# A change to a kernel

A Trainium2 kernel in raw Bass. Each change is traced through the code before it is run; then its result is given, and at the end why.

## The inputs

From the reference program:

~~~python
D_MODEL = 1024
BATCH = 1
SEQ = 512
DEPTH = 1
CHUNK = 64
N_META = 16
Q_BLOCK = 128
HEAD_DIM = 64
H_SB = 8
H_DIFF = 4
D_SB = H_SB * HEAD_DIM
D_DIFF = H_DIFF * 2 * HEAD_DIM
D_MIX = D_SB + D_DIFF
D_IN = 3 * D_SB + 3 * D_DIFF
N_BUCKETS = 32
MAX_DISTANCE = 128
N_EXPERTS = 32
TOP_K = 4
D_FF = D_MODEL
SWIGLU_ALPHA = 1.702
SWIGLU_LIMIT = 7.0
EXPERT_BLOCK = 128
NORM_EPS = 1e-6
SUBLN_EPS = 1e-5
NEG_BIG = -1e30
kernel_name = "hymba_stickbreak_diffattn_gptoss_moe"
_drawn_inputs = setup_inputs
def setup_inputs(seed: int = 0) -> dict:
    key = jax.random.key(seed)
    ks = jax.random.split(key, 20)
    f32 = jnp.float32
    nrm = lambda k, shape, s: jax.random.normal(k, shape, f32) * s
    return {
        "x": nrm(ks[0], (BATCH, SEQ, D_MODEL), 1.0),
        "meta_tokens": nrm(ks[1], (N_META, D_MODEL), 1.0),
        "rel_bias": nrm(ks[2], (N_BUCKETS, H_DIFF), 0.3),
        "attn_norm": 1.0 + nrm(ks[3], (DEPTH, D_MODEL), 0.02),
        "w_in": nrm(ks[4], (DEPTH, D_MODEL, D_IN), D_MODEL ** -0.5),
        "w_out": nrm(ks[5], (DEPTH, D_MIX, D_MODEL), D_MIX ** -0.5),
        "lambda_q1": nrm(ks[6], (DEPTH, HEAD_DIM), 0.1),
        "lambda_k1": nrm(ks[7], (DEPTH, HEAD_DIM), 0.1),
        "lambda_q2": nrm(ks[8], (DEPTH, HEAD_DIM), 0.1),
        "lambda_k2": nrm(ks[9], (DEPTH, HEAD_DIM), 0.1),
        "subln_gain": 1.0 + nrm(ks[10], (DEPTH, 2 * HEAD_DIM), 0.02),
        "ffn_norm": 1.0 + nrm(ks[11], (DEPTH, D_MODEL), 0.02),
        "w_router": nrm(ks[12], (DEPTH, D_MODEL, N_EXPERTS), D_MODEL ** -0.5),
        "b_router": nrm(ks[13], (DEPTH, N_EXPERTS), 0.01),
        "w1": nrm(ks[14], (DEPTH, N_EXPERTS, D_MODEL, 2 * D_FF), D_MODEL ** -0.5),
        "b1": nrm(ks[15], (DEPTH, N_EXPERTS, 2 * D_FF), 0.01),
        "w2": nrm(ks[16], (DEPTH, N_EXPERTS, D_FF, D_MODEL), D_FF ** -0.5),
        "b2": nrm(ks[17], (DEPTH, N_EXPERTS, D_MODEL), 0.01),
        "final_norm": 1.0 + nrm(ks[18], (D_MODEL,), 0.02),
    }
def setup_inputs(seed=0):
    import zlib
    import numpy as np
    out = dict(_drawn_inputs(seed))
    spreads = {}
    factors = {'lambda_k2': 4.229, 'b1': 8.0, 'b2': 8.0, 'final_norm': 2.905}
    for name, (base, spread) in spreads.items():
        noise = np.random.default_rng([zlib.crc32(name.encode()), seed]).standard_normal(out[name].shape)
        drawn = base * np.exp(spread * noise) if base else spread * noise
        out[name] = __import__('jax').numpy.asarray(drawn.astype(out[name].dtype))
    for name, factor in factors.items():
        out[name] = (out[name] * factor).astype(out[name].dtype)
    return out
~~~

## The kernel

This version passes the check below. Parts that the changes do not touch are left out, as marked.

~~~python
import numpy as np
import concourse.bass as bass
from concourse import mybir
from contextlib import ExitStack
F32 = mybir.dt.float32
BF16 = mybir.dt.bfloat16
I32 = mybir.dt.int32
U32 = mybir.dt.uint32
ACT = mybir.ActivationFunctionType
ALU = mybir.AluOpType
AX = mybir.AxisListType
P = 128
D = 1024
KT = D // P
T = 512
TT = T // P
META = 16
NKEY = META + T
HD = 64
HS, HF = 8, 4
NE, TOPK = 32, 4
SLOTS = 32
Q = P // SLOTS
QD = D // Q
THR = T // SLOTS
AHEAD = 64
MAXBLK = (T * TOPK + NE * (SLOTS - 1)) // SLOTS
NG = MAXBLK + 7
CH = 8192
WID = [META + P * (t + 1) for t in range(TT)]
ZW = sum(WID)
HALVES = ((3, 0), (2, 1))
HW = ZW // 2
ROUNDS = HS
REL0 = NKEY - 1
NREL = 656
NEG, FAR = -1e30, 3e38
# ... lines 38 to 45 stand in the diff
NCT = T_I32 + NG
B_MASK, B_TRI, B_ONE, B_TOK = 0, 128, 256, 384
NCB = 384 + 12
def rel_bucket(rel):
    n = abs(rel)
    b = n if n < 8 else 8 + sum(n >= 8 * 16.0 ** (i / 8) - 1e-6 for i in range(1, 8))
# ... lines 52 to 55 left out
def shape_constants():
    a = np.zeros((P, NCA), np.float32)
    p, c = np.arange(P)[:, None], np.arange(P)[None, :]
    a[:, C_ID:C_ID + P] = p == c
    a[:, C_SLOT:C_SLOT + SLOTS] = 1 + np.arange(SLOTS)
    a[:, C_EXP:C_EXP + 1] = np.where(p < 3 * NE, p % NE, -1)
    ct = np.zeros((P, NCT), np.float32)
    ct[:, T_IE:T_IE + NE] = np.arange(NE)
    ct[:, T_IG:T_IG + NG] = np.arange(NG)
    ct[:, T_THR:T_THR + THR - 1] = SLOTS * np.arange(1, THR)
    ct[:, T_THR + THR - 1] = -1
    ct[:, T_I32:T_I32 + NG] = SLOTS * np.arange(NG)
    ct[:, T_PL:T_PL + NE] = place_of_rank()
    e = np.arange(P) % NE
    a[:, C_CM] = np.where(e < 2, 0, NE)
    a[:, C_CA] = np.where(e < 2, e - 2, e)
# ... lines 72 to 78 stand in the diff
    b[:, B_ONE:B_ONE + P] = 1.0
    for t in range(TT):
        b[:, B_TOK + 3 * t] = np.arange(P)
        b[:, B_TOK + 3 * t + 1] = t
        b[:, B_TOK + 3 * t + 2] = 1.0
    hot = np.zeros((NE, NREL), np.float32)
# ... lines 85 to 94 left out
def build(nc, I, out):
    ctx = ExitStack()
    with ctx:
        def sb(name, shape, dt=F32):
            return ctx.enter_context(nc.sbuf_tensor("sb_" + name, shape, dt))
        def sem(name):
# ... lines 101 to 107 stand in the diff
        def slot(i):
            return arena[:, i * CH:(i + 1) * CH].rearrange("p (h k n) -> p h k n", h=2, k=KT)
        def w1t(par):
            return arena[:, 3 * par * CH:(3 * par + 2) * CH].rearrange("p (k n) -> p k n", k=KT)
        def w2t(par):
            return arena[:, (3 * par + 2) * CH:(3 * par + 3) * CH].rearrange("p (k n) -> p k n", k=KT)
# ... lines 114 to 137 left out
        fgain = arena[:, 0:D]
        fh = arena[:, D:5 * D].rearrange("p (t d) -> p t d", t=TT)
        fsq = arena[:, 5 * D:9 * D].rearrange("p (t d) -> p t d", t=TT)
        fg = arena[:, 9 * D:13 * D].rearrange("p (t d) -> p t d", t=TT)
        wo = slot(2)
        o = 3 * CH
        qs = arena[:, o:o + 4 * T].rearrange("p (f q) -> p f q", f=4)
        o += 4 * T
        qd = arena[:, o:o + 4 * T].rearrange("p (f q) -> p f q", f=4)
        o += 4 * T
# ... lines 148 to 151 left out
        res = arena[:, 4 * CH - TT * D:4 * CH].rearrange("p (t d) -> p t d", t=TT)
        o = 4 * CH
        h = arena[:, o:o + TT * D].rearrange("p (t d) -> p t d", t=TT)
# ... lines 155 to 157 left out
        mixT = arena[:, o:o + HF * T].rearrange("p (k n) -> p k n", k=HF)
        cstage = arena[:, o:o + NCB]
        o += KT * NKEY
        vreg = arena[:, o:o + 5 * D]
        v = vreg.rearrange("p (t d) -> p t d", t=5)
        o += 5 * D
        bias = arena[:, o:o + HF * NKEY].rearrange("p (h c) -> p h c", h=HF)
        bchunk = arena[0:NE, o:o + D]
        mid = arena[0:NE, o + D:o + D + D // 2].bitcast(BF16)
        o += HF * NKEY
        left = arena[:, o:6 * CH]
        gain = vreg[:, 0:D]
        turnd = vreg[:, 2 * D:2 * D + 5 * P].rearrange("p (i n) -> p i n", i=5)
        stage = [vreg[:, D:2 * D], vreg[:, 2 * D:3 * D]]
        stT = [vreg[:, (3 + i) * D:(4 + i) * D].rearrange("p (k n) -> p k n", k=KT) for i in range(2)]
        mx = vreg[0:META, 3 * D:4 * D]
# ... lines 174 to 182 left out
        ntop, tot, rt = (route[:, 512 + i * TT:512 + (i + 1) * TT] for i in range(3))
        g1f, g2f, v8 = route[:, 544:576], route[:, 576:608], route[:, 608:640].rearrange("p (t e) -> p t e", t=TT)
        work = sb("work", [P, 5 * 512])
        def turned(o):
            return work[:, o:o + QD].rearrange("p (k s) -> p k s", k=KT)
        xg = [work[:, 0:QD], work[:, QD:2 * QD]]
# ... lines 189 to 195 stand in the diff
        o += 4 * HD
        identb = work[:, o:o + P // 2].bitcast(BF16)
        o += P // 2
        assert o >= 3 * QD
        ct = work[:, o:o + NCT]
        o += NCT
        cb = work[:, o:o + NCB // 2].bitcast(BF16)
        o += NCB // 2
        msk = work[:, o:o + TT * NE // 2].bitcast(BF16).rearrange("p (t e) -> p t e", t=TT)
        o += TT * NE // 2
        nbrep = work[0:NE, o:o + P // 2].bitcast(BF16)
        o += P // 2
        cmp = work[0:NE, o:o + NG // 2].bitcast(BF16)
        o += NG // 2
        nbt = work[0:NE, o:o + 20]
        nblk = nbt[:, 1 + THR:2 + THR]
        i8u = work[:, o + 20:o + 28].bitcast(U32)
        o += 28
        hot = work[0:NE, o:o + NREL]
# ... lines 215 to 224 left out
        ca = sb("ca", [P, NCA])
        ident = ca[:, C_ID:C_ID + P]
        ball = sb("ball", [P, 3 * D], BF16)
        g6 = sb("g6", [P, TT, NE, 6], BF16)
        osq = sb("osq", [P, P])[:, :]
        acol = sb("acol", [P, KT])
        g6c = sb("g6c", [P, TT, 6], BF16)
        rk = sb("rk", [P, TT, NE])
        slots = sb("slots", [P, TT, P], BF16)
        selb = sb("selb", [P, 2, SLOTS], BF16)
        egf = sb("egf", [P, NG])
        b64 = sb("b64", [P, NG])
        gates = sb("gates", [P, NG])
        sidx = sb("sidx", [P, NG], I32)
        etab = sb("etab", [1, NG], I32)
        btabi = sb("btabi", [1, NE], I32)
        ptab = sb("ptab", [1, NG - 2], I32)
# ... lines 242 to 248 stand in the diff
        nm, nx, ny, eps6, eps5 = sm[:, 29:33], sm[:, 33:34], sm[:, 34:35], sm[:, 35:36], sm[:, 38:39]
        ones1 = sm[:, 39:40]
        nx5, ny5 = sm[:, 40:45], sm[:, 45:50]
        PS = ctx.enter_context(nc.psum_tensor("PS", [P, 8, 512], F32))
        PF = PS[:, :, :].rearrange("p b n -> p (b n)")
        ca_in, cb_in, gain_in, meta_in = sem("ca_in"), sem("cb_in"), sem("gain_in"), sem("meta_in")
        x_in = [sem(f"x_in{t}") for t in range(TT)]
# ... lines 256 to 279 left out
        h_out, xfT_done, xfT_ready = sem("h_out"), sem("xfT_done"), sem("xfT_ready")
# ... lines 281 to 290 left out
        w1_full = [[sem(f"w1_full{par}{c}") for c in range(4)] for par in range(2)]
        w2_full = [[sem(f"w2_full{par}{c}") for c in range(2)] for par in range(2)]
        slots_ready, list_done, list_step, list_ready = (sem("slots_ready"), sem("list_done"),
                                                         sem("list_step"), sem("list_ready"))
        xg_in = [sem("xg_in0"), sem("xg_in1")]
        xT_ready, sel_ready = sem("xT_ready"), sem("sel_ready")
        up_done, y_done = sem("up_done"), sem("y_done")
        w1_read, w2_read = sem("w1_read"), sem("w2_read")
        gat_ready, sig_ready, hid_step, act_ready = sem("gat_ready"), sem("sig_ready"), sem("hid_step"), sem("act_ready")
        actT_ready, y_ready, y_out = sem("actT_ready"), sem("y_ready"), sem("y_out")
# ... lines 301 to 323 left out
        def w1v(e, c):
            return I["w1"][e, c * QD:(c + 1) * QD, :].rearrange("(p j) n -> p j n", j=2)
        def w2v(e, c):
            return I["w2"][e, 2 * c * QD:2 * (c + 1) * QD, :].rearrange("(p j) n -> p j n", j=4)
        def w2d(par, c):
            return w2t(par)[:, 4 * c:4 * c + 4, :]
        def quarters(row):
            return row.rearrange("p (c q m) -> p q c m", c=Q, q=Q)
        def quartered(row):
            return row.rearrange("p (q c m) -> p q c m", c=Q, q=Q)
        @block.sync
        def _(sp):
            sp.dma_start(mx, I["meta_tokens"]).then_inc(meta_in, 16)
            for t in range(TT):
                sp.dma_start(h[:, t, :], I["x"][t * P:(t + 1) * P, :]).then_inc(x_in[t], 16)
# ... lines 339 to 352 left out
            sp.dma_start(bias, bass.AP(btab, REL0 - META - (T - P), [[NREL - 1, P], [P * NREL, HF], [1, NKEY]]))\
# ... lines 354 to 363 left out
            for t in range(TT):
                sp.dma_start(res[:, t, :], I["x"][t * P:(t + 1) * P, :]).then_inc(x_in[t], 16)
# ... lines 366 to 373 left out
            sp.dma_start(gain, I["ffn_row"].to_broadcast([P, D])).then_inc(gain_in, 16)
            sp.wait_ge(oT_done, HF)
            for c in range(2, 4):
                w1_load(0, c)
            sp.wait_ge(half_kept, 2 * TT)
            sp.wait_ge(sc_done, 2 * HF * TT)
            w1_load(1, 0)
# ... lines 381 to 387 stand in the diff
                else:
                    sp.wait_ge(op_done, 2 * TT)
                    sp.dma_start(w2d(0, 0), w2v(0, 0)).then_inc(w2_full[0][0], 16)
# ... lines 391 to 397 stand in the diff
                sp.wait_ge(xf_out[t], 32 if t == TT - 1 else 16)
            sp.wait_ge(tab_ready, 1)
            sp.wait_ge(xT_ready, 2)
            sp.dma_start(w2d(0, 1), w2v(0, 1)).then_inc(w2_full[0][1], 16)
            w1_load(1, 1)
            w1_load(1, 3)
            for c in range(2):
                sp.dma_start(w2d(1, c), w2v(1, c)).then_inc(w2_full[1][c], 16)
            with sp.Fori(1, NE // 2) as i:
                for par in range(2):
                    e = sp.value_load(order[0:1, bass.ds(2 * i + par, 1)], min_val=0, max_val=NE - 1)
                    last = sp.value_load(btabi[0:1, bass.ds(2 * i + (par - 2), 1)], min_val=1, max_val=MAXBLK)
                    for c in range(4):
                        sp.wait_ge(w1_read, 4 * last + c)
                        sp.dma_start(w1t(par)[:, 2 * c:2 * c + 2, :],
                                     I["w1"][bass.ds(e, 1), c * QD:(c + 1) * QD, :]
                                     .rearrange("e (p j) n -> p (e j) n", j=2)).then_inc(w1_full[par][c], 16)
                    for c in range(2):
                        sp.wait_ge(w2_read if c == 0 else y_done, last)
                        sp.dma_start(w2d(par, c),
                                     I["w2"][bass.ds(e, 1), 2 * c * QD:2 * (c + 1) * QD, :]
                                     .rearrange("e (p j) n -> p (e j) n", j=4)).then_inc(w2_full[par][c], 16)
            nb = sp.value_load(btabi[0:1, NE - 1:NE], min_val=1, max_val=MAXBLK)
            sp.wait_ge(up_done, nb)
# ... lines 422 to 428 stand in the diff
            sp.wait_ge(out_out, 16 * TT)
        @block.gpsimd
        def _(pool):
            step = Steps(pool, pool_step)
            pool.dma_start(cstage, I["cb"]).then_inc(cb_in, 16)
            zero = Steps(pool, zeros_ready)
            zero(nc.gpsimd.memset(arena[:, 3 * CH + 8 * T:3 * CH + 8 * T + 2 * ZW], 0.0))
# ... lines 436 to 440 left out
            step(nc.gpsimd.memset(ball[:, :], 0.0))
            low = ball[0:NE, :]
            for c in range(3):
                src = I["b1"][:, c * D:(c + 1) * D] if c < 2 else I["b2"]
                pool.dma_start(bchunk, src).then_inc(bch_in, 16)
                pool.wait_ge(bch_in, 16 * (c + 1))
                cols = slice(c * D, (c + 1) * D)
                step(nc.gpsimd.tensor_copy(low[:, cols], bchunk))
                step(nc.gpsimd.tensor_tensor(bchunk, bchunk, low[:, cols], ALU.subtract))
                step(nc.gpsimd.tensor_copy(mid, bchunk))
                step(nc.gpsimd.tensor_copy(ball[NE:2 * NE, cols], mid))
                step(nc.gpsimd.tensor_tensor(bchunk, bchunk, mid, ALU.subtract))
                step(nc.gpsimd.tensor_copy(ball[2 * NE:3 * NE, cols], bchunk))
# ... lines 454 to 474 left out
            for t in range(2, TT):
# ... lines 476 to 482 left out
                late(nc.gpsimd.tensor_tensor(row, row, part[0], ALU.subtract))
                late(nc.gpsimd.tensor_copy(part[1], row))
                nc.gpsimd.tensor_tensor(part[2], row, part[1], ALU.subtract).then_inc(late_gates, 1)
            def gather(n, b):
                if not (isinstance(n, int) and n == 0):
                    pool.wait_ge(gather_turn, n)
                pool.wait_ge(list_ready, n + 1)
                nc.gpsimd.tensor_tensor(sm[:, 36:37], ones1, ones1, ALU.mult).then_inc(gather_turn, 1)
                pool.indirect_dma_start(out=xg[b], out_offset=None, in_=xfd, in_offset=bass.IndirectOffsetOnAxis(
# ... lines 492 to 501 stand in the diff
            gather(0, 0)
# ... lines 503 to 525 stand in the diff
            pool.wait_ge(y_out, nb * 16)
        @block.scalar
        def _(act):
            step = Steps(act, act_step)
            def rsqrt(src, y, n, eps):
                rows = slice(0, src.shape[0])
                step(nc.scalar.activation(y, src, ACT.Ln, scale=1.0 / n, bias=eps[rows]))
                act.activation(y, y, ACT.Exp, scale=-0.5).then_inc(rinv_ready, 1)
            act.preload_act_table_set("natural_log_exp_and_others")
            act.dma_start(ca[:, :], I["ca"]).then_inc(ca_in, 16)
# ... lines 536 to 540 left out
            for i in range(5):
                rows = META if i == 0 else P
                act.wait_ge(meta_in if i == 0 else x_in[i - 1], 16)
# ... lines 544 to 546 left out
                act.activation(vreg[0:rows, part * D:(part + 1) * D], srcs[i], ACT.Square,
                               accum_out=ss[0:rows, i:i + 1]).then_inc(ss_done, 1)
            act.wait_ge(ss_done, 5)
            rsqrt(ss, rinv, D, eps6)
            act.wait_ge(root_first, 1)
            for i in range(5):
                rows = META if i == 0 else P
                act.activation(turnd[0:rows, i, 0:rows], ident[0:rows, 0:rows], ACT.Copy,
                               scale=rinv[0:rows, i:i + 1]).then_inc(diag_ready, 1)
# ... lines 556 to 645 left out
            def token_root(t):
# ... lines 647 to 649 left out
                act.activation(stage[t % 2], res[:, t, :], ACT.Square, accum_out=ss[:, t:t + 1])\
                    .then_inc(hsq_done, 1)
                act.wait_ge(hsq_done, t + 1)
                rsqrt(ss[:, t:t + 1], rinv[:, t:t + 1], D, eps6)
            def token_scale(t):
                act.wait_ge(root_ready, t + 1)
                act.activation(quartered(stage[t % 2]), quarters(res[:, t, :]), ACT.Copy, scale=rinv[:, t:t + 1])\
# ... lines 657 to 684 left out
            def sigmoid(n, b):
                act.wait_ge(gat_ready, n + 1)
                act.activation(PS[:, 2 + b, 0:QD], gat[b], ACT.Sigmoid, scale=HID_ALPHA).then_inc(sig_ready, 1)
            act.wait_ge(tab_ready, 1)
            nb = act.value_load(btabi[0:1, NE - 1:NE], min_val=1, max_val=MAXBLK)
            sigmoid(0, 0)
            with act.Fori(0, (MAXBLK + 1) // 2) as i:
                for b in range(2):
                    g = 2 * i + b
                    with act.If(g < nb):
                        act.preload_act_table(ACT.Sigmoid)
                        with act.If(g + 1 < nb):
                            sigmoid(g + 1, 1 - b)
                        act.nop()
                    act.nop()
            act.preload_act_table_set("natural_log_exp_and_others")
            for u in (0, 2):
                for t in (u, u + 1):
                    act.wait_ge(x_in[t], 48)
                    act.activation(fsq[:, t, :], fh[:, t, :], ACT.Square, accum_out=ss[:, t:t + 1]).then_inc(fin_sq, 1)
                act.wait_ge(fin_sq, u + 2)
                rsqrt(ss[:, u:u + 2], rinv[:, u:u + 2], D, eps6)
# ... lines 707 to 711 left out
        def _(dve):
# ... lines 713 to 717 left out
            def rsqrt(src, y, n, eps, ready, count):
                rows = slice(0, src.shape[0])
                dve.wait_ge(ready, count)
                step(nc.vector.tensor_scalar(nx[rows], src, 1.0 / n, eps, ALU.mult, ALU.add))
                step(nc.vector.tensor_scalar(ny[rows], y, y, nx[rows], ALU.mult, ALU.mult))
                step(nc.vector.tensor_scalar(ny[rows], ny[rows], -0.5, 1.5, ALU.mult, ALU.add))
                step(nc.vector.tensor_tensor(y, y, ny[rows], ALU.mult))
            def rsqrt_units(src, y, nx, ny, n, eps, ready, count):
                dve.wait_ge(ready, count)
                step(nc.vector.tensor_scalar(nx, src, 1.0 / n, eps, ALU.mult, ALU.add))
                step(nc.vector.tensor_tensor(ny, y, y, ALU.mult))
                step(nc.vector.tensor_tensor(ny, ny, nx, ALU.mult))
                step(nc.vector.tensor_scalar(ny, ny, -0.5, 1.5, ALU.mult, ALU.add))
# ... lines 731 to 742 left out
            for n, i in enumerate((1, 2, 3, 4, 0)):
                dve.wait_ge(tr_done, n + 1)
                s = 2 * (i % 4) if i else 2
                rows, c0 = (P, META + (i - 1) * P) if i else (META, 0)
                for b in range(2):
                    nc.vector.tensor_tensor(nT[:, 4 * b:4 * b + 4, c0:c0 + rows],
                                            PS[:, s + b, :].rearrange("p (k n) -> p k n", k=4)[:, :, 0:rows],
# ... lines 750 to 789 left out
            step(nc.vector.tensor_tensor(nlam, lsum[:, 1:2], lsum[:, 0:1], ALU.subtract))
            step(nc.vector.tensor_scalar(nlam, nlam, -LAMBDA_INIT, None, ALU.add))
# ... lines 792 to 816 left out
            def scores(i):
# ... lines 818 to 827 left out
                if lo:
                    if hh == 0:
                        dve.wait_ge(lo_ready, 1)
                    for s in range(2):
                        nc.vector.tensor_tensor_reduce(
                            scb[c][:, s, 0:lo], losc[:, (s * HF + hh) * META:(s * HF + hh + 1) * META], bt[:, 0:lo],
                            1.0, FAR,
                            ALU.add, ALU.min, nmd[:, c, 2 + s:3 + s]).then_inc(dve_step, 1)
                        step.n += 1
                    dve.wait_ge(dve_step, step.n)
                for s in range(2):
                    nc.vector.tensor_tensor_reduce(
                        scb[c][:, s, lo:w], PS[:, n + s, 0:w - lo], bt[:, lo:w], 1.0,
                        nmd[:, c, 2 + s:3 + s] if lo else FAR,
                        ALU.add, ALU.min, nmd[:, c, s:s + 1]).then_inc(sc_ready, 1)
            def difference(i):
# ... lines 844 to 850 left out
                nc.vector.scalar_tensor_tensor(p0, p1, rid[:, c, 2:3], p0, ALU.mult, ALU.add)\
# ... lines 852 to 862 left out
            def half_rows(m):
                t, n = m % TT, m // TT
                dve.wait_ge(half_done, m + 1)
                dve.wait_ge(x_in[t], 32)
                part = res[:, t, n * 512:(n + 1) * 512]
                nc.vector.tensor_tensor(part, PS[:, 5, :], part, ALU.add).then_inc(half_kept, 1)
# ... lines 869 to 894 left out
            def token_rows(u):
                t, n = u // 2, u % 2
                dve.wait_ge(op_done, u + 1)
                nc.vector.tensor_tensor(res[:, t, n * 512:(n + 1) * 512], PS[:, u % 4, :],
                                        res[:, t, n * 512:(n + 1) * 512], ALU.add).then_inc(h_ready, 1)
            def token_root(t):
                dve.wait_ge(rinv_ready, 2 + t + 1)
                y = rinv[:, t:t + 1]
                step(nc.vector.tensor_scalar(nx, ss[:, t:t + 1], 1.0 / D, 1e-6, ALU.mult, ALU.add))
                step(nc.vector.tensor_scalar(ny, y, y, nx, ALU.mult, ALU.mult))
                step(nc.vector.tensor_scalar(ny, ny, -0.5, 1.5, ALU.mult, ALU.add))
                nc.vector.tensor_tensor(y, y, ny, ALU.mult).then_inc(root_ready, 1)
                dve.wait_ge(root_ready, t + 1)
            def choose(t):
# ... lines 909 to 912 left out
                nc.vector.scalar_tensor_tensor(row, PS[:, 6 + t % 2, 0:NE], rinv[:, t:t + 1], br,
                                               ALU.mult, ALU.add).then_inc(lg_read, 1)
# ... lines 915 to 921 left out
                step(nc.vector.tensor_reduce(gr[:, t, :], oh.rearrange("p k e -> p e k"), AX.X, ALU.add))
                nc.vector.tensor_copy(msk[:, t, :], gr[:, t, :]).then_inc(msk_ready, 1)
            def weigh(t):
# ... lines 925 to 931 left out
                step(nc.vector.tensor_tensor(g2f, g1f, part[0], ALU.subtract))
                step(nc.vector.tensor_copy(part[1], g2f))
                step(nc.vector.tensor_tensor(part[2], g2f, part[1], ALU.subtract))
            step(nc.vector.memset(onesf, 1.0))
            step(nc.vector.tensor_copy(nb2[:, 1:2], onesb[0:NE, 0:1]))
            step(nc.vector.tensor_scalar(erep, onesb[0:NE, :], ca[0:NE, C_EXP:C_EXP + 1], None, ALU.mult))
            step(nc.vector.tensor_copy(ee[:, 0:1], ca[0:NE, C_EXP:C_EXP + 1]))
# ... lines 939 to 963 left out
            for q in range(Q):
                nc.vector.scalar_tensor_tensor(quartered(stage[1])[:, q], quarters(res[:, 3, :])[:, q], rinv[:, 3:4],
# ... lines 966 to 973 left out
            step(nc.vector.tensor_scalar(code, nblk, ca[0:NE, C_CM:C_CM + 1], ca[0:NE, C_CA:C_CA + 1],
                                         ALU.mult, ALU.add))
            nc.vector.tensor_scalar(keyd, ident[0:NE, 0:NE], code, None, ALU.mult).then_inc(code_ready, 1)
            step(nc.vector.tensor_scalar(nbrep, cb[0:NE, B_ONE:B_ONE + P], nblk, float(SLOTS), ALU.mult, ALU.mult))
# ... lines 978 to 984 left out
            def slot_places(e, start):
                for t in range(TT):
                    nc.vector.tensor_scalar(slots[:, t, :].rearrange("p (q s) -> p q s", s=SLOTS),
                                            ca[:, C_SLOT:C_SLOT + SLOTS].unsqueeze(1).to_broadcast([P, Q, SLOTS]),
                                            start, rk[:, t, bass.ds(e, 1)], ALU.add, ALU.is_equal)\
                        .then_inc(slots_ready, 1)
                nc.vector.tensor_copy(g6c[:, :, :], g6[:, :, bass.ds(e, 1), :].rearrange("p t e c -> p t (e c)"))\
                    .then_inc(slots_ready, 1)
            def slot_list(n):
                e = dve.value_load(etab[0:1, n:n + 1] if isinstance(n, int) else etab[0:1, bass.ds(n, 1)],
                                   min_val=0, max_val=NE - 1)
                dve.wait_ge(list_done, n)
                slot_places(e, b64[:, bass.ds(n, 1)])
            def slot_rows(n, b, r):
                if not (isinstance(r, int) and r == 0):
# ... lines 1000 to 1018 stand in the diff
                                                1.0, msk, ALU.add, ALU.mult))
            dve.wait_ge(g6_ready, TT)
            dve.wait_ge(late_gates, 2)
            slot_places(0, 0.0)
            step(nc.vector.tensor_scalar(at, ie0, place, None, ALU.is_equal))
            dve.wait_ge(places_done, 1)
            nc.vector.tensor_scalar(later, PS[0:NE, 7, 0:NE], place, None, ALU.is_ge).then_inc(nb_ready, 1)
            step(nc.vector.memset(c6[:, :], 0.0))
# ... lines 1027 to 1030 left out
            step(nc.vector.tensor_tensor(ends[:, 1:2], ends[:, 0:1], nblk, ALU.subtract))
            step(nc.vector.tensor_scalar(cin, ct[0:NE, T_IG:T_IG + NG], ends[:, 1:2], None, ALU.is_ge))
            step(nc.vector.tensor_copy(ee[:, 1:2], ends[:, 0:1]))
            nc.vector.tensor_tensor(cin, cin, cmp, ALU.subtract).then_inc(cmp_ready, 1)
# ... lines 1035 to 1037 left out
            step(nc.vector.tensor_tensor(b64[:, :], ct[:, T_I32:T_I32 + NG], PS[:, 5, 128:128 + NG], ALU.subtract))
            step(nc.vector.tensor_copy(prow, PS[0:1, 5, 0:NG]))
            slot_list(1)
            step(nc.vector.scalar_tensor_tensor(ptab[:, :], prow[:, 2:NG], float(AHEAD), prow[:, 0:NG - 2],
                                                ALU.mult, ALU.add))
            step(nc.vector.tensor_copy(order[:, :], PS[0:1, 4, NE:2 * NE]))
            step(nc.vector.tensor_copy(btabi[:, :], PS[0:1, 4, 0:NE]))
            nc.vector.memset(nx, 0.0).then_inc(tab_ready, 1)
            def selector(n, b):
                nc.vector.tensor_scalar(selb[:, b, :], ca[:, C_EXP:C_EXP + 1].to_broadcast([P, SLOTS]),
                                        egf[:, bass.ds(n, 1)], None, ALU.is_equal).then_inc(sel_ready, 1)
            def turn_rows(b, r):
                dve.wait_ge(xg_in[b], r * 16 + 16)
# ... lines 1051 to 1056 stand in the diff
            def hidden(n, b, r):
# ... lines 1058 to 1065 stand in the diff
                nc.vector.scalar_tensor_tensor(gat[b], lin, 1.0, gat[b], ALU.add, ALU.mult).then_inc(act_ready, 1)
# ... lines 1067 to 1087 stand in the diff
                for b in range(2):
                    g = 2 * i + b
# ... lines 1090 to 1104 stand in the diff
            for u in (0, 2):
                for t in (u, u + 1):
                    dve.wait_ge(x_in[t], 48)
                    nc.vector.tensor_tensor(fg[:, t, :], fh[:, t, :], fgain, ALU.mult).then_inc(fin_gain, 1)
            for u in (0, 2):
                rsqrt_units(ss[:, u:u + 2], rinv[:, u:u + 2], nx5[:, u:u + 2], ny5[:, u:u + 2], D, 1e-6,
# ... lines 1111 to 1116 left out
        def _(pe):
            mm = nc.tensor.matmul
            pe.wait_ge(consts_ready, 2)
            pe.wait_ge(hot_in, 32)
            for b in range(2):
                mm(PS[0:HF, b, 0:328], rs[0:NE, 0:HF], hot[:, b * 328:(b + 1) * 328],
                   start=True, stop=True).then_inc(brow_mm, 1)
            for i in (1, 2, 3, 4, 0):
                rows = META if i == 0 else P
                pe.wait_ge(meta_in if i == 0 else x_in[i - 1], 16)
# ... lines 1127 to 1132 left out
                for k in range(KT):
                    last = nc.tensor.transpose(PS[:, s + k // 4, (k % 4) * P:(k % 4) * P + rows],
                                               raw[0:rows, k * P:(k + 1) * P], ident[0:rows, 0:rows])
                last.then_inc(tr_done, 1)
            pe.wait_ge(nT_ready, 10)
            def root_rows():
                pe.wait_ge(ones_ready, 1)
                pe.wait_ge(diag_ready, 5)
                for i in range(1, 5):
                    mm(PS[:, 1, (i - 1) * P:i * P], osq, turnd[:, i, :], start=True, stop=True)
                mm(PS[:, 3, 0:META], osq[0:META, :], turnd[0:META, 0, 0:META], start=True, stop=True)\
                    .then_inc(rrow_done, 1)
            def project(k0, k1):
                for i in range(k0, k1):
# ... lines 1147 to 1160 left out
                    if g in (0, 3):
                        last = mm(PS[:, b, :], w[:, k, f * P:(f + 1) * P], nT[:, k, META:NKEY], **io)
                    elif g in (1, 4):
                        n = NKEY // 2
                        mm(PS[:, b, 0:n], w[:, k, f * P:(f + 1) * P], nT[:, k, 0:n], **io)
                        last = mm(PS[:, b + 1, 0:n], w[:, k, f * P:(f + 1) * P], nT[:, k, n:NKEY], **io)
                    elif f < 4:
                        last = mm(PS[:, b, :], nT[:, k, META + f * P:META + (f + 1) * P], w[:, k, :], **io)
                    else:
                        for c in range(4):
                            last = mm(PS[c * 32:c * 32 + META, b, 0:P], nT[:, k, 0:META],
# ... lines 1172 to 1174 left out
            def stick_scores(r):
# ... lines 1176 to 1179 left out
                def part(s, high, sem=None):
                    rows = slice(s * HD, (s + 1) * HD)
                    for t, c0, x, a, b in low:
                        if (x > 0) == high:
                            o = (HW - 512) * s + a - 512 if high else a
                            last = mm(PS[:, 2 if high else s, o:o + b - a], qs[rows, f, t * P:(t + 1) * P],
                                      kT[rows, f, a - c0:b - c0], start=True, stop=True, skip_group_check=True)
# ... lines 1187 to 1226 left out
            def stick_values(r):
# ... lines 1228 to 1234 left out
                for i, t in enumerate(tiles):
                    col = P * sorted(tiles).index(t)
                    for b in range(t + 2):
                        for s in range(2):
# ... lines 1239 to 1243 left out
                            last = mm(PS[s * HD:(s + 1) * HD, ring, col:col + P],
# ... lines 1245 to 1275 left out
            def diff_scores(i):
# ... lines 1277 to 1283 left out
                for s in range(2):
                    rows = slice(s * HD, (s + 1) * HD)
                    qh = qd[rows, hh, t * P:(t + 1) * P]
                    last = mm(PS[:, b0 + s, 0:w - lo], qh, kT[rows, 4 + hh, lo:w], start=True, stop=True)
# ... lines 1288 to 1303 left out
            def diff_product(i):
# ... lines 1305 to 1307 left out
                for j, b in enumerate([*range(t + 1), 4]):
                    last = mm(PS[:, 6 + i % 2, 0:P], aTb[i % 2][:, b, :],
                              v[:, b, 512 + hh * P:512 + (hh + 1) * P], start=j == 0, stop=b == 4)
                last.then_inc(o_done, 1)
            def diff_far_scores():
                for s in range(2):
                    rows = slice(s * HD, (s + 1) * HD)
                    if s == 1:
                        pe.wait_ge(lo_done, 1)
                    for hh in range(HF):
                        last = mm(PS[:, 5, (s * HF + hh) * META:(s * HF + hh + 1) * META],
                                  qd[rows, hh, (TT - 1) * P:TT * P], kT[rows, 4 + hh, 0:META],
                                  start=True, stop=True, skip_group_check=True)
                    last.then_inc(lo_done, 1)
            def out_half(m, k0, k1):
# ... lines 1323 to 1330 left out
                for k in range(k0, k1):
                    last = mm(PS[:, 5, :], qs[:, k, t * P:(t + 1) * P], wo[:, n, k, :], start=k == 0, stop=k == 3)
# ... lines 1333 to 1347 left out
            def out_part(u, k0, k1):
# ... lines 1349 to 1351 left out
                for k in range(k0, k1):
                    last = mm(PS[:, u % 4, :], mixT[:, k, t * P:(t + 1) * P], wo[:, n, 4 + k, :],
# ... lines 1354 to 1369 left out
            def turn_tokens(t):
                for half in range(2):
# ... lines 1372 to 1374 left out
                    for k in range(4 * half, 4 * half + 4):
                        last = nc.tensor.transpose(PS[:, 4 + half, (k % 4) * P:(k % 4 + 1) * P],
                                                   res[:, t, k * P:(k + 1) * P], ident)
                    last.then_inc(xfT_done, 1)
            def logits(t):
# ... lines 1380 to 1383 left out
                for k in range(KT):
# ... lines 1385 to 1388 left out
                    last = mm(PS[:, 6 + t % 2, 0:NE], stT[t % 2][:, k, :], wr[:, k, :], start=k == 0, stop=k == KT - 1)
# ... lines 1390 to 1405 left out
            for t in range(TT):
# ... lines 1407 to 1409 left out
                for t2 in range(t):
                    mm(dst, onesb, msk[:, t2, :], start=t2 == 0, stop=False)
                if t == TT - 1:
                    pe.wait_ge(msk_ready, TT)
                    for t2 in range(TT):
                        last = mm(PS[0:NE, 7, 0:1], msk[:, t2, :], onesb[:, 0:1], start=t2 == 0, stop=t2 == TT - 1)
                    last.then_inc(rank_done, 1)
                last = mm(dst, strib, msk[:, t, :], start=t == 0, stop=True)
            last.then_inc(rank_done, 1)
            pe.wait_ge(code_ready, 1)
            mm(PS[0:NE, 7, 0:NE], onesf, keyd, start=True, stop=True).then_inc(codes_done, 1)
            pe.wait_ge(place_ready, 1)
            mm(PS[0:NE, 7, 0:NE], onesf, keyd, start=True, stop=True).then_inc(places_done, 1)
            def slot_product(n):
                pe.wait_ge(slots_ready, n * 5 + 5)
                for t in range(TT):
                    last = mm(PS[:, 5, 0:6], slots[:, t, :], g6c[:, t, :], start=t == 0, stop=t == TT - 1)
                last.then_inc(list_done, 1)
            slot_product(0)
            pe.wait_ge(nb_ready, 1)
            mm(PS[0:NE, 7, 0:2], later, nb2, start=True, stop=True).then_inc(bs_done, 1)
            pe.wait_ge(cmp_ready, 1)
            mm(PS[:, 5, 0:NG], onesb[0:NE, :], cmp, start=True, stop=True)
            mm(PS[:, 5, 128:128 + NG], nbrep, cmp, start=True, stop=True)
            mm(PS[:, 5, 256:256 + NG], erep, cin, start=True, stop=True)
            mm(PS[0:1, 4, 0:NE], ee[:, 1:2], at, start=True, stop=True)
            mm(PS[0:1, 4, NE:2 * NE], ee[:, 0:1], at, start=True, stop=True).then_inc(tab_done, 1)
            def places_of(n):
                both = pe.value_load(ptab[0:1, n:n + 1] if isinstance(n, int) else ptab[0:1, bass.ds(n, 1)],
                                     min_val=0, max_val=AHEAD * NE + NE)
                return both % AHEAD, both // AHEAD
            def group(c):
                return slice(c * SLOTS, (c + 1) * SLOTS)
            def up(g, at_place, par, b):
                w = w1t(par).rearrange("p k (a c n) -> p k a c n", a=4, c=Q)
                for k in range(KT):
                    if k % 2 == 0:
                        pe.wait_ge(w1_full[par][k // 2], (at_place // 2) * 16 + 16)
                    for c in range(Q):
                        last = mm(PS[group(c), b, :].rearrange("p (a n) -> p a n", a=4),
# ... lines 1450 to 1452 left out
                pe.wait_ge(sel_ready, g + 1)
                bias1 = ball[:, 0:2 * D].rearrange("p (a c n) -> p a c n", a=4, c=Q)
                for c in range(Q):
                    last = mm(PS[group(c), b, :].rearrange("p (a n) -> p a n", a=4), selb[:, b, :],
                              bias1[:, :, c, :], start=False, stop=True)
                last.then_inc(up_done, 1)
            def up_of(g, at_place, b):
                pe.wait_ge(xT_ready, g + 1)
                with pe.If(at_place % 2 == 0):
                    up(g, at_place, 0, b)
# ... lines 1463 to 1487 stand in the diff
            pe.wait_ge(tab_ready, 1)
            nb = pe.value_load(btabi[0:1, NE - 1:NE], min_val=1, max_val=MAXBLK)
            slot_product(2)
            up_of(1, places_of(1)[0], 1)
            slot_product(3)
            with pe.Fori(0, (MAXBLK + 1) // 2) as i:
                for b in range(2):
                    g = 2 * i + b
                    with pe.If(g < nb):
                        here, following = places_of(g)
                        with pe.If(here % 2 == 0):
# ... lines 1499 to 1501 left out
                        pe.nop()
                        with pe.If(g + 2 < nb):
                            up_of(g + 2, following, b)
                        pe.nop()
                    pe.nop()
def kernel(**inputs):
# ... lines 1508 to 1511 left out
    for name, value in inputs.items():
        value = np.ascontiguousarray(value)
# ... lines 1514 to 1518 left out
    arrays["in_attn_cols"] = np.ascontiguousarray(arrays["in_attn_norm"].reshape(KT, P).T)
    arrays["in_ffn_cols"] = np.ascontiguousarray(arrays["in_ffn_norm"].reshape(KT, P).T)
    arrays["in_ffn_row"] = np.ascontiguousarray(
        arrays["in_ffn_norm"].reshape(Q, Q, D // Q // Q).swapaxes(0, 1).reshape(1, D))
    arrays |= {"in_ca": a, "in_ct": ct, "in_cb": b, "in_hot": hot}
    nc = bacc.Bacc("TRN2", target_bir_lowering=False, num_devices=1, dynamic_dma_scratch_size=7168)
    aps = {n[3:]: nc.dram_tensor(n, v.shape, F32, kind="ExternalInput").ap() for n, v in arrays.items()}
    out = nc.dram_tensor("out", (T, D), F32, kind="ExternalOutput").ap()
    build(nc, aps, out)
    r = run_bass_kernel_spmd(nc, [arrays], core_ids=[0])
    return r.results[0]["out"].reshape(1, T, D)
~~~

## The check

Each version is built for the chip and then run in the instruction-level simulator with its race detector on. The run must end, and the outputs must be finite and agree with the reference within bounds. A version can fail by a data race, a semaphore race, a deadlock, NaN or inf, wrong values, a read of memory that it has not written, or a refusal by the build. The simulator fills memory that was never written with NaN and refuses most reads of bytes that still belong to an earlier tile.

## Change 1, to the kernel above

~~~diff
--- before.py
+++ after.py
@@ -38,8 +38,8 @@
 LAMBDA_INIT = 0.2
 HID_LIMIT, HID_ALPHA = 7.0, 1.702
 STRIDE = 17
-C_ID, C_SLOT, C_EXP, C_D, C_B, C_R, C_CM, C_CA = 0, 128, 160, 161, 162, 163, 164, 165
-NCA = 166
+C_ID, C_SLOT, C_EXP, C_D, C_B, C_CM, C_CA = 0, 128, 160, 161, 162, 163, 164
+NCA = 165
 T_IE, T_IG, T_THR = 0, 32, 32 + NG
 T_PL = T_THR + THR
 T_I32 = T_PL + NE
@@ -72,7 +72,6 @@
     spare = Q * T + np.arange(P)
     a[:, C_D] = np.arange(P) // SLOTS - spare
     a[:, C_B] = spare
-    a[:, C_R] = T + np.arange(P) % SLOTS
     b = np.zeros((P, NCB), np.float32)
     b[:, B_MASK:B_MASK + P] = p <= c
     b[:, B_TRI:B_TRI + P] = p < c
@@ -101,7 +100,7 @@
             return ctx.enter_context(nc.semaphore(name))
         btab = nc.dram_tensor("btab", [HF, P, NREL], F32, kind="Internal")
         xfd = nc.dram_tensor("xfd", [Q * T + P, QD], F32, kind="Internal").ap()
-        acc = nc.dram_tensor("accd", [T + SLOTS, D], F32, kind="Internal").ap()
+        acc = nc.dram_tensor("accd", [Q * (T + SLOTS), QD], F32, kind="Internal").ap()
         def token_tile(table, t):
             return table[Q * P * t:Q * P * (t + 1), :].rearrange("(p c) n -> p (c n)", c=Q)
         arena = sb("arena", [P, 6 * CH])
@@ -189,7 +188,7 @@
         xT = turned(2 * QD)
         gat = [work[:, 3 * QD:4 * QD], work[:, 4 * QD:5 * QD]]
         actT = turned(5 * QD)
-        yb = [work[b * SLOTS:(b + 1) * SLOTS, 6 * QD:10 * QD] for b in range(2)]
+        yb = [work[:, (6 + b) * QD:(7 + b) * QD] for b in range(2)]
         brow = work[0:HF, 0:NREL]
         o = NREL
         lamv = work[:, o:o + 4 * HD].rearrange("p (a d) -> p a d", a=4)
@@ -242,7 +241,7 @@
         order = sb("order", [1, NE], I32)
         gidx = sb("gidx", [P, 2], I32)
         sidc = sb("sidc", [P, 2], I32)
-        c6 = sb("c6", [P, 9])
+        c6 = sb("c6", [P, 8])
         sm = sb("sm", [P, 50])
         ss, rs, rinv = sm[:, 0:5], sm[:, 5:13], sm[:, 13:18]
         gcol, nlam, lsum = sm[:, 22:23], sm[:, 23:24], sm[:, 24:26]
@@ -381,7 +380,7 @@
             w1_load(1, 2)
             for t in range(TT):
                 sp.wait_ge(h_ready, 2 * (t + 1))
-                sp.dma_start(acc[t * P:(t + 1) * P, :],
+                sp.dma_start(token_tile(acc, t),
                              res[:, t, :]).then_inc(h_out, 16)
                 if t < TT - 1:
                     sp.wait_ge(xf_ready, t + 1)
@@ -391,7 +390,7 @@
                     sp.wait_ge(xf_last, Q)
                 sp.dma_start(token_tile(xfd, t),
                              stage[t % 2]).then_inc(xf_out[t], 16)
-            sp.dma_start(acc[T:T + SLOTS, :], res[0:SLOTS, 0, :]).then_inc(h_out, 16)
+            sp.dma_start(acc[Q * T:Q * T + P, :], res[:, 0, 0:QD]).then_inc(h_out, 16)
             sp.dma_start(xfd[Q * T:Q * T + P, :], stage[1][:, 0:QD]).then_inc(xf_out[TT - 1], 16)
             sp.wait_ge(h_out, 16 * (TT + 1))
             for t in range(TT):
@@ -422,7 +421,7 @@
             sp.dma_start(fgain, I["final_norm"].to_broadcast([P, D])).then_inc(acc_in, 16)
             sp.wait_ge(y_out, nb * 16)
             for t in range(TT):
-                sp.dma_start(fh[:, t, :], acc[t * P:(t + 1) * P, :]).then_inc(x_in[t], 16)
+                sp.dma_start(fh[:, t, :], token_tile(acc, t)).then_inc(x_in[t], 16)
             for t in range(TT):
                 sp.wait_ge(fin_odd if t % 2 else fin_ready, t // 2 + 1)
                 sp.dma_start(out[t * P:(t + 1) * P, :], fg[:, t, :]).then_inc(out_out, 16)
@@ -492,10 +491,10 @@
                     ap=gidx[:, b:b + 1], axis=0)).then_inc(xg_in[b], 16)
             def scatter(n, b):
                 pool.wait_ge(scatter_turn, n + 1)
-                pool.wait_ge(y_ready, 5 * n + 5)
+                pool.wait_ge(y_ready, 2 * n + 2)
                 nc.gpsimd.tensor_tensor(sm[:, 37:38], ones1, ones1, ALU.mult).then_inc(scatter_turn, 1)
                 pool.indirect_dma_start(out=acc, out_offset=bass.IndirectOffsetOnAxis(
-                    ap=sidc[0:SLOTS, b:b + 1], axis=0), in_=yb[b], in_offset=None,
+                    ap=sidc[:, b:b + 1], axis=0), in_=yb[b], in_offset=None,
                     compute_op=ALU.add).then_inc(y_out, 16)
             for t in range(TT):
                 pool.wait_ge(xf_out[t], 32 if t == TT - 1 else 16)
@@ -503,23 +502,25 @@
             gather(1, 1)
             pool.wait_ge(tab_ready, 1)
             nb = pool.value_load(btabi[0:1, NE - 1:NE], min_val=1, max_val=MAXBLK)
-            for n in (2, 3, 4):
+            for n in (2, 3):
                 pool.wait_ge(xT_ready, n - 1)
                 gather(n, n % 2)
             pool.wait_ge(h_out, 16 * (TT + 1))
             nc.gpsimd.tensor_tensor(sm[:, 37:38], ones1, ones1, ALU.mult).then_inc(scatter_turn, 1)
             nc.gpsimd.tensor_tensor(sm[:, 21:22], ones1, ones1, ALU.mult).then_inc(added, 2)
             scatter(0, 0)
+            pool.wait_ge(xT_ready, 3)
+            gather(4, 0)
             with pool.Fori(0, MAXBLK // 2) as i:
                 for b in range(2):
                     g = 2 * i + (1 + b)
                     with pool.If(g < nb):
-                        pool.wait_ge(xT_ready, g + 3)
-                        gather(g + 4, 1 - b)
                         pool.wait_ge(added, g + 1)
                         pool.wait_ge(y_out, g * 16)
                         nc.gpsimd.tensor_tensor(sm[:, 21:22], ones1, ones1, ALU.mult).then_inc(added, 1)
                         scatter(g, 1 - b)
+                        pool.wait_ge(xT_ready, g + 3)
+                        gather(g + 4, 1 - b)
                     pool.nop()
             pool.wait_ge(xg_in[0], (nb + 5) // 2 * 16)
             pool.wait_ge(xg_in[1], (nb + 4) // 2 * 16)
@@ -1000,19 +1001,17 @@
                     dve.wait_ge(xg_in[b], r * 16)
                 dve.wait_ge(list_done, n + 1)
                 nc.vector.tensor_copy(c6[:, 0:6], PS[:, 5, 0:6]).then_inc(list_step, 1)
-                dve.wait_ge(list_step, 5 * n + 1)
+                dve.wait_ge(list_step, 4 * n + 1)
                 nc.vector.tensor_scalar(c6[:, 6:7], c6[:, 4:5], float(P), c6[:, 3:4], ALU.mult, ALU.add)\
                     .then_inc(list_step, 1)
                 nc.vector.tensor_scalar(c6[:, 7:8], c6[:, 5:6], ca[:, C_D:C_D + 1], ca[:, C_B:C_B + 1],
                                         ALU.mult, ALU.add).then_inc(list_step, 1)
-                nc.vector.tensor_scalar(c6[:, 8:9], c6[:, 5:6], ca[:, C_R:C_R + 1], ca[:, C_R:C_R + 1],
-                                        ALU.mult, ALU.subtract).then_inc(list_step, 1)
                 nc.vector.tensor_scalar(gates[:, bass.ds(n, 1)], c6[:, 0:1], c6[:, 1:2], c6[:, 2:3],
                                         ALU.add, ALU.add).then_inc(list_step, 1)
-                dve.wait_ge(list_step, 5 * n + 5)
+                dve.wait_ge(list_step, 4 * n + 4)
                 nc.vector.tensor_scalar(gidx[:, b:b + 1], c6[:, 6:7], float(Q), c6[:, 7:8], ALU.mult, ALU.add)\
                     .then_inc(list_ready, 1)
-                nc.vector.tensor_tensor(sidx[:, bass.ds(n, 1)], c6[:, 6:7], c6[:, 8:9], ALU.subtract)\
+                nc.vector.tensor_scalar(sidx[:, bass.ds(n, 1)], c6[:, 6:7], float(Q), c6[:, 7:8], ALU.mult, ALU.add)\
                     .then_inc(idx_kept, 1)
             dve.wait_ge(rank_done, 2)
             step(nc.vector.scalar_tensor_tensor(rk[:, :, :], PS[:, 6, 64:64 + P].rearrange("p (t e) -> p t e", t=TT),
@@ -1051,6 +1050,8 @@
                 nc.vector.transpose(xT.rearrange("p (c j) s -> p c j s", j=2),
                                     xg[b].rearrange("p (c q j) -> p c j q", c=Q, j=2)).then_inc(xT_ready, 1)
             def turn_hidden(n, b):
+                if not (isinstance(n, int) and n == 0):
+                    dve.wait_ge(y_done, n)
                 dve.wait_ge(act_ready, n + 1)
                 nc.vector.transpose(actT.rearrange("p (c j) s -> p c j s", j=4),
                                     gat[b].rearrange("p (c q j) -> p c j q", c=2, j=4)).then_inc(actT_ready, 1)
@@ -1058,8 +1059,8 @@
                 gate, lin = PS[:, b, 0:QD], PS[:, b, QD:2 * QD]
                 dve.wait_ge(up_done, n + 1)
                 nc.vector.tensor_scalar(gat[b], gate, HID_LIMIT, None, ALU.min).then_inc(gat_ready, 1)
+                turn_rows(1 - b, r)
                 nc.vector.tensor_scalar(lin, lin, HID_LIMIT, -HID_LIMIT, ALU.min, ALU.max).then_inc(hid_step, 1)
-                turn_rows(1 - b, r)
                 dve.wait_ge(sig_ready, n + 1)
                 nc.vector.tensor_tensor(gat[b], gat[b], PS[:, 2 + b, 0:QD], ALU.mult).then_inc(hid_step, 1)
                 dve.wait_ge(hid_step, 2 * n + 2)
@@ -1067,21 +1068,19 @@
             def outputs(n, b):
                 dve.wait_ge(y_done, n + 1)
                 dve.wait_ge(added, n + 1)
-                for c in range(Q):
-                    rows = slice(c * SLOTS, (c + 1) * SLOTS)
-                    nc.vector.tensor_scalar(yb[b][:, c * QD:(c + 1) * QD], PS[rows, 4, 0:QD],
-                                            gates[rows, bass.ds(n, 1)], None, ALU.mult).then_inc(y_ready, 1)
+                nc.vector.tensor_scalar(yb[b], PS[:, 4 + 2 * b, 0:QD], gates[:, bass.ds(n, 1)], None, ALU.mult)\
+                    .then_inc(y_ready, 1)
                 nc.vector.tensor_copy(sidc[:, b:b + 1], sidx[:, bass.ds(n, 1)]).then_inc(y_ready, 1)
             nb = dve.value_load(btabi[0:1, NE - 1:NE], min_val=1, max_val=MAXBLK)
+            turn_rows(0, 0)
             selector(0, 0)
             selector(1, 1)
-            turn_rows(0, 0)
             slot_rows(1, 1, 0)
             slot_list(2)
+            hidden(0, 0, 0)
+            turn_hidden(0, 0)
             slot_rows(2, 0, 1)
             slot_list(3)
-            hidden(0, 0, 0)
-            turn_hidden(0, 0)
             slot_rows(3, 1, 1)
             slot_list(4)
             with dve.Fori(0, (MAXBLK + 1) // 2) as i:
@@ -1090,15 +1089,13 @@
                     with dve.If(g < nb):
                         with dve.If(g + 1 < nb):
                             hidden(g + 1, 1 - b, i + 1)
+                            turn_hidden(g + 1, 1 - b)
                         with dve.Else():
                             turn_rows(b, i + 1)
                         dve.nop()
+                        outputs(g, b)
                         slot_rows(g + 4, b, i + 2)
                         slot_list(g + 5)
-                        outputs(g, b)
-                        with dve.If(g + 1 < nb):
-                            turn_hidden(g + 1, 1 - b)
-                        dve.nop()
                         selector(g + 2, b)
                     dve.nop()
             dve.wait_ge(acc_in, 16)
@@ -1463,25 +1460,25 @@
                 with pe.Else():
                     up(g, at_place, 1, b)
                 pe.nop()
-            def down(g, at_place, par):
+            def down(g, at_place, par, b):
                 w = w2t(par)
                 for k in range(KT):
                     if k % 4 == 0:
                         pe.wait_ge(w2_full[par][k // 4], (at_place // 2) * 16 + 16)
                     for n in range(Q):
-                        last = mm(PS[group(n), 4, 0:QD], actT[:, k, :],
+                        last = mm(PS[group(n), 4 + 2 * b, 0:QD], actT[:, k, :],
                                   w[:, k, n * QD:(n + 1) * QD], start=False, stop=k == KT - 1)
                     if k == 3:
                         last.then_inc(w2_read, 1)
                 last.then_inc(y_done, 1)
             def finish_block(g, at_place, par, b):
-                slot_product(g + 4)
-                pe.wait_ge(sel_ready, g + 2)
+                pe.wait_ge(sel_ready, g + 1)
                 for n in range(Q):
-                    mm(PS[group(n), 4, 0:QD], selb[:, b, :], ball[:, 2 * D + n * QD:2 * D + (n + 1) * QD],
+                    mm(PS[group(n), 4 + 2 * b, 0:QD], selb[:, b, :], ball[:, 2 * D + n * QD:2 * D + (n + 1) * QD],
                        start=True, stop=False)
                 pe.wait_ge(actT_ready, g + 1)
-                down(g, at_place, par)
+                down(g, at_place, par, b)
+                slot_product(g + 4)
             slot_product(1)
             pe.wait_ge(xT_ready, 1)
             up(0, 0, 0, 0)
~~~

### Trace

1. Hunks, in diff order.
- Constants: C_R goes, C_CM and C_CA shift down one, NCA is 165.
- Its fill line goes.
- `acc` becomes [Q*(T+SLOTS), QD] = [2176, 256].
- `yb[b]` becomes 128 partitions by 256 columns of `work`.
- `c6` has 8 columns.
- SP stores the residual through `token_tile`; the spare rows become 128 x 256; the final loads change alike.
- `scatter` waits `2*n+2` on y_ready and uses 128 indices.
- Pool: gather(4) moves behind scatter(0), and gather(g+4) behind scatter(g).
- `slot_rows`: four list_step counts; sidx takes gidx's formula.
- `turn_hidden` gains a y_done wait; `hidden` turns rows before the lin clamp.
- `outputs`: one full-height multiply from bank 4+2b; the DVE prologue and loop are reordered.
- PE: `down` and the bias go to bank 4+2b, the sel_ready wait falls to g+1, slot_product(g+4) goes after down.

2. Indices. Is each accumulator row correct and unique? A valid slot has c6[5]=1, so c6[7] = p//32 - spare + spare = p//32. The index is 4*token + p//32. An empty slot gives 0*4 + 2048 + p, at most 2175, inside 2176 rows. Within one expert block tokens differ and the four groups differ by p//32; spare rows differ by p. The DMA page of the Trainium skill requires unique indices in an accumulating scatter, and that holds.

3. Columns. Row 4*token+c of `acc` holds columns 256c to 256c+255, from `"(p c) n -> p (c n)"`. PE group n computes `w[:, k, n*QD:(n+1)*QD]` on partitions 32n to 32n+31, so partition p holds quarter p//32, the same quarter as its index. The final load uses the same view. The spare store covers rows 2048 to 2175 from `res[:, 0, 0:QD]`, 128 x 256, so accumulation there starts from written values. SP waits h_out 80 before w1_load(1,1), which lands on arena 28672 to 32767, exactly `res`. No load overtakes the wider spare read.

4. Counts in slot_rows. The copy takes list_step to 4n+1; columns 6, 7 and the gate take it to 4n+4, which is the wait. `c6[:, 8:9]` has no printed reader left, and `C_R` none. Some lines are left out, so a use there cannot be excluded, but none is printed. y_ready gets two increments per output, against `2*n+2`.

5. Work overlap. NG=102, NCT=284, so ct is 976 to 1259, cb 1260 to 1457, msk 1458 to 1521, nbrep 1522 to 1585, cmp 1586 to 1636, nbt and i8u to 1664, hot from 1665. yb is now 1536 to 2047 on all partitions, and the old one reached 2559 on 64. The new bytes are on partitions 64 to 127 in both and 0 to 31 or 32 to 63 in the other's half. Does anything there still live? i8u is the named full-height overlay, and the routing stage precedes this. nbrep and cmp are read by PE before tab_done; outputs(0) waits y_done 1, after those in PE order. hot serves the first matmuls. Lines 215 to 224 are left out.

6. Early hidden(0) and turn_hidden(0). gat[0] (768 to 1023) covers ct's start; actT (1280 to 1535) covers cb and msk. Might slot_rows(2) or slot_list(3), now later, read them? They read bank 5, etab, c6, ca, rk, g6 and b64, none in `work`. The PE matmuls on onesb and strib precede up(0), whose up_done hidden(0) awaits.

7. Prologue by hand.
- turn_rows(0,0) needs gather 0, which needs list_ready 1, earlier.
- slot_rows(1) needs list_done 2: PE slot_product(1), before up(0), fed by slot_list(1).
- hidden(0): up(0) needs xT_ready 1 and sel_ready 1, both issued. Its turn_rows(1,0) needs gather 1, list_ready 2, issued.
- SP's wait xT_ready 2 is thereby met, and w1_load(1,1) follows for up(1).
- slot_rows(2): list_done 3, from slot_product(2) fed by slot_list(2), behind up(0).
- slot_rows(3): list_done 4, from slot_product(3), behind up_of(1), which needs xT_ready 2 and sel_ready 2.
No circle.

8. Loop g=0. hidden(1) needs up_done 2; turn_rows(0,1) needs xg_in[0] 32 from gather 2, whose list_ready 3 exists. turn_hidden(1) waits y_done 1: finish_block(0) needs sel_ready 1, actT_ready 1 and w2, all earlier. outputs(0) needs added 1; Pool adds 2 after gather 3 (xT_ready 2, list_ready 4) and h_out. scatter(0) gets y_ready 2. gather(4) needs xT_ready 3, done in hidden(1), and list_ready 5: slot_rows(4), whose list_done 5 comes from slot_product(4) after down(0), fed by slot_list(4). selector(2) then lets up(2) pass at sel_ready 3. Closed.

9. Middle trip, g=10. hidden(11) turns block 12, from gather 12, issued after scatter(8), which needs outputs(8): two trips back. outputs(10) needs added 11, raised in Pool trip 9 after y_out 144, which scatter 8 meets. Pool trip 9 is reached after gather(12), whose list_ready 13 is slot_rows(12) in DVE trip 8. Does moving the gather behind the scatter stall DVE? No wait points forward.

10. Last trip, g=nb-1. The Else turns row block nb+1, making xT_ready nb+2, equal to the wait g+3. list_ready nb+4 comes from slot_rows(nb+3), fed by slot_product(nb+3) in finish_block(nb-1). Total gathers nb+4 match the two final xg_in waits. With nb=95 the largest list index is 99, under 102.

11. PSUM. Banks: up 0/1, sigmoid 2/3, output 4/6, list 5. Bank 6 earlier held logits and ranks; DVE read `PS[:, 6, 64:64 + P]` before the tables and thus before actT_ready 2. Bank 4's table rows are read before tab_ready, for which PE waits. Can finish_block(g+2) overwrite bank 4+2b under outputs(g)? PE must pass sel_ready g+3 in up(g+2), from selector(g+2), which DVE issues after outputs(g) and after a list_step self-wait; the PSUM page of the Trainium skill calls the VectorE queue strict FIFO. The start flag clears one bank per 32-partition group, so the four groups do not disturb each other.

12. Weaker sel_ready. finish_block(g) needs selector(g), which is count g+1. selector(g+2) overwrites selb[b] only after outputs(g) waited y_done g+1, later than the bias read. Enough.

13. Other reuse. actT: y_done n means down(n-1) has read it. yb and sidc: outputs(n+2) waits added n+3, raised after y_out (n+1)*16, with only one scatter in flight. xT: turn_rows follows up_done n+1. gat[b]: hidden(n+2) follows up(n+2), behind finish_block(n), which waited actT_ready n+1. In `hidden` the lin clamp and the multiply still make 2n+2. The new multiply takes one PSUM input and a [P,1] SBUF scalar, a legal form.

14. Weighing. No fault emerged. The riskiest new access is the early turn_hidden(g+1) writing actT ahead of outputs(g), closed by `dve.wait_ge(y_done, n)`; next is bank 4+2b's reuse, closed by `sel_ready`. What remains open is unprinted overlay and naming. The forecast is a pass.

Verdict before the run: it passes the check (chance of passing: 88 in 100).

### Result

The version passed the check.

## Why change 1 passed

A near version deadlocked:

~~~text
DeadlockException: Deadlock detected!
simulate(): machine quiescent with 15 timeline(s) still parked — deadlock:
  Core 0: PL waits for DVE, DVE waits for PL.
  The program has branches, so an instruction said to be still to come may never run.
  Core 0: PL is stuck at I-474 (TensorTensor, kernel.py:489): list_ready (Sem226) is 4 and must be >= 5. DVE I-2030 (TensorScalarPtr, kernel.py:1010) would add 1, but comes 13 instructions after I-4263, where DVE is stuck; 1 more instruction would add to it.
[cut]
~~~

From that version to this one:

~~~diff
--- before.py
+++ after.py
@@ -503,5 +503,5 @@
             pool.wait_ge(tab_ready, 1)
             nb = pool.value_load(btabi[0:1, NE - 1:NE], min_val=1, max_val=MAXBLK)
-            for n in (2, 3, 4):
+            for n in (2, 3):
                 pool.wait_ge(xT_ready, n - 1)
                 gather(n, n % 2)
@@ -510,14 +510,16 @@
             nc.gpsimd.tensor_tensor(sm[:, 21:22], ones1, ones1, ALU.mult).then_inc(added, 2)
             scatter(0, 0)
+            pool.wait_ge(xT_ready, 3)
+            gather(4, 0)
             with pool.Fori(0, MAXBLK // 2) as i:
                 for b in range(2):
                     g = 2 * i + (1 + b)
                     with pool.If(g < nb):
-                        pool.wait_ge(xT_ready, g + 3)
-                        gather(g + 4, 1 - b)
                         pool.wait_ge(added, g + 1)
                         pool.wait_ge(y_out, g * 16)
                         nc.gpsimd.tensor_tensor(sm[:, 21:22], ones1, ones1, ALU.mult).then_inc(added, 1)
                         scatter(g, 1 - b)
+                        pool.wait_ge(xT_ready, g + 3)
+                        gather(g + 4, 1 - b)
                     pool.nop()
             pool.wait_ge(xg_in[0], (nb + 5) // 2 * 16)
~~~

The break could come easiest at Pool's fifth gather. `gather(4, 0)` waits `list_ready` 5, and the fifth increment is `slot_rows(4)`. Change 1 puts `outputs(g)` ahead of `slot_rows(g + 4, b, i + 2)` in DVE's loop, and `outputs(0)` waits `added` 1 before it writes. Pool first raises `added` at `.then_inc(added, 2)`.

The near version kept `for n in (2, 3, 4):` ahead of that increment. Pool there waits for `list_ready` 5, while DVE waits for `added` 1 before it reaches `slot_rows(4)`. The message fits: `list_ready` is 4 and must be >= 5, with DVE's I-2030 coming 13 instructions after the stuck I-4263. The message does not name I-4263's wait, but it says that DVE waits for PL, and in the code the only wait on Pool ahead of `slot_rows(4)` that is still unmet is the one on `added`.

This version gathers 2 and 3, raises `added` to 2, scatters block 0 and only then waits `xT_ready` 3 and gathers 4, so the circle is open. In the original kernel the same early gather was safe because `slot_rows(g + 4, b, i + 2)` stood before `outputs(g)`.

In the loop, Pool trip g begins with `added` at g + 1, already enough for `outputs(g)`; whether the loop's move alone matters was not run. The deciding rule comes from the code: a wait blocks everything behind it in its engine's stream. The message confirms it.

The trace in hindsight. The forecast was right. Step 8 decided it: it puts "Pool adds 2 after gather 3" before `outputs(0)`, and `gather(4)` after `scatter(0)`, with `list_ready` 5 from `slot_rows(4)`. Steps 9 and 10 carry the order on: `added` 11 after `y_out` 144, and nb+4 gathers.

No conclusion proved false here, but step 11 names the wrong guard for bank 6: `finish_block(1)` issues its bias matmuls into that bank before `pe.wait_ge(actT_ready, g + 1)`, so it is PE's earlier waits, the one on `tab_ready` among them, that keep them behind DVE's read of the ranks. Steps 4 and 5 rested partly on left-out lines: other uses of `C_R`, and the routing stage's use of `i8u`. The pass settles both doubts for the simulated run only; it settles nothing about the chip.

To carry over. When a consumer's output step is moved ahead of the step that prepares a later block's indices, check that the partner queue raises the output's permission before it waits for those indices, above all in the prologue's first trips.
